# Finer output tail for the last token block, an extra half-width opening matmul, and a new SBUF home for the softmax row minimum and row sum

A Trainium2 kernel in raw Bass, reviewed for correctness before it was run.

## The reference

~~~python
import jax, jax.numpy as jnp
from jax import lax
import numpy as np
D_MODEL = 1024
BATCH = 1
SEQ = 512
DEPTH = 1
CHUNK = 64
Q_BLOCK = 2 * CHUNK
MIX_WIDTH = D_MODEL
POOL_WIDTH = MIX_WIDTH // 2
POOL_WINDOWS = (2, 4, 8, 16)
POOL_GROUP = POOL_WIDTH // len(POOL_WINDOWS)
ATTN_WIDTH = MIX_WIDTH - POOL_WIDTH
ATTN_HEADS = 8
HEAD_DIM = ATTN_WIDTH // ATTN_HEADS
IN_WIDTH = POOL_WIDTH + 3 * ATTN_WIDTH + ATTN_HEADS
PEER_HEADS = 8
PEER_KEYS = 128
PEER_EXPERTS = PEER_KEYS * PEER_KEYS
PEER_QUERY = 256
PEER_TOPK = 16
PEER_TOKEN_BLOCK = 128
EPS = 1e-6
kernel_name = "hybrid_pool_fox_peer_block"
def rms_norm(x, g):
    xf = x.astype(jnp.float32)
    y = xf * lax.rsqrt(jnp.mean(xf * xf, axis=-1, keepdims=True) + EPS)
    return (y * g.astype(jnp.float32)).astype(x.dtype)
def pool_mixer(p, w_pool, pool_scale):
    B, S, _ = p.shape
    pf = p.astype(jnp.float32)
    cs = jnp.cumsum(pf, axis=1)
    cs = jnp.concatenate([jnp.zeros_like(cs[:, :1]), cs], axis=1)
    t = jnp.arange(S)
    outs = []
    for gi, w in enumerate(POOL_WINDOWS):
        sl = slice(gi * POOL_GROUP, (gi + 1) * POOL_GROUP)
        start = jnp.maximum(t + 1 - w, 0)
        win_sum = cs[:, 1:, sl] - cs[:, start, sl]
        cnt = (t + 1 - start).astype(jnp.float32)[None, :, None]
        outs.append(win_sum / cnt - pf[:, :, sl])
    pooled = jnp.stack(outs, axis=2).astype(p.dtype)
    y = jnp.einsum('bsgc,gcd->bsgd', pooled, w_pool).reshape(B, S, POOL_WIDTH)
    return y * pool_scale
def forgetting_attention(q, k, v, log_f):
    B, S, H, Dh = q.shape
    F = jnp.cumsum(log_f, axis=1).transpose(0, 2, 1)
    scale = Dh ** -0.5
    outs = []
    for i in range(S // Q_BLOCK):
        q0 = i * Q_BLOCK
        kv_len = q0 + Q_BLOCK
        s = jnp.einsum('bqhd,bkhd->bhqk', q[:, q0:kv_len], k[:, :kv_len]).astype(jnp.float32) * scale
        s = s + F[:, :, q0:kv_len, None] - F[:, :, None, :kv_len]
        qpos = q0 + jnp.arange(Q_BLOCK)
        kpos = jnp.arange(kv_len)
        s = jnp.where(kpos[None, :] <= qpos[:, None], s, -jnp.inf)
        pr = jax.nn.softmax(s, axis=-1)
        outs.append(jnp.einsum('bhqk,bkhd->bqhd', pr.astype(v.dtype), v[:, :kv_len]))
    return jnp.concatenate(outs, axis=1)
def peer_ffn(h, w_query, sub_keys, expert_u, expert_v):
    B, S, D = h.shape
    T = B * S
    ht = h.reshape(T, D)
    q = (ht @ w_query).reshape(T, PEER_HEADS, 2, PEER_QUERY // 2)
    s1 = jnp.einsum('thc,kc->thk', q[:, :, 0], sub_keys[0]).astype(jnp.float32)
    s2 = jnp.einsum('thc,kc->thk', q[:, :, 1], sub_keys[1]).astype(jnp.float32)
    v1, i1 = lax.top_k(s1, PEER_TOPK)
    v2, i2 = lax.top_k(s2, PEER_TOPK)
    cand_s = (v1[..., :, None] + v2[..., None, :]).reshape(T, PEER_HEADS, PEER_TOPK * PEER_TOPK)
    cand_i = (i1[..., :, None] * PEER_KEYS + i2[..., None, :]).reshape(T, PEER_HEADS, PEER_TOPK * PEER_TOPK)
    top_s, top_pos = lax.top_k(cand_s, PEER_TOPK)
    expert_idx = jnp.take_along_axis(cand_i, top_pos, axis=-1)
    gates = jax.nn.softmax(top_s, axis=-1).astype(h.dtype)
    nb = T // PEER_TOKEN_BLOCK
    def block(args):
        xb, idx, g = args
        u = expert_u[idx]
        a = jax.nn.gelu(jnp.einsum('thkd,td->thk', u, xb), approximate=False)
        return jnp.einsum('thk,thkd->td', g * a, expert_v[idx])
    y = lax.map(block, (ht.reshape(nb, PEER_TOKEN_BLOCK, D),
                        expert_idx.reshape(nb, PEER_TOKEN_BLOCK, PEER_HEADS, PEER_TOPK),
                        gates.reshape(nb, PEER_TOKEN_BLOCK, PEER_HEADS, PEER_TOPK)))
    return y.reshape(B, S, D)
def setup_inputs(seed: int = 0) -> dict:
    key = jax.random.key(seed)
    ks = jax.random.split(key, 16)
    f32 = jnp.float32
    nrm = lambda k, shape, s: jax.random.normal(k, shape, f32) * s
    return {
        "x": jax.random.normal(ks[0], (BATCH, SEQ, D_MODEL), f32),
        "norm1_g": 1.0 + nrm(ks[1], (DEPTH, D_MODEL), 0.02),
        "w_in": nrm(ks[2], (DEPTH, D_MODEL, IN_WIDTH), D_MODEL ** -0.5),
        "b_forget": jax.random.uniform(ks[3], (DEPTH, ATTN_HEADS), f32, 1.0, 4.0),
        "q_norm_g": 1.0 + nrm(ks[4], (DEPTH, ATTN_HEADS, HEAD_DIM), 0.02),
        "k_norm_g": 1.0 + nrm(ks[5], (DEPTH, ATTN_HEADS, HEAD_DIM), 0.02),
        "w_pool": nrm(ks[6], (DEPTH, len(POOL_WINDOWS), POOL_GROUP, POOL_GROUP), POOL_GROUP ** -0.5),
        "pool_scale": 1.0 + nrm(ks[7], (DEPTH, POOL_WIDTH), 0.02),
        "w_out": nrm(ks[8], (DEPTH, MIX_WIDTH, D_MODEL), MIX_WIDTH ** -0.5),
        "norm2_g": 1.0 + nrm(ks[9], (DEPTH, D_MODEL), 0.02),
        "w_query": nrm(ks[10], (DEPTH, D_MODEL, PEER_HEADS * PEER_QUERY), D_MODEL ** -0.5),
        "peer_sub_keys": nrm(ks[11], (DEPTH, 2, PEER_KEYS, PEER_QUERY // 2), (PEER_QUERY // 2) ** -0.5),
        "expert_u": nrm(ks[12], (DEPTH, PEER_EXPERTS, D_MODEL), D_MODEL ** -0.5),
        "expert_v": nrm(ks[13], (DEPTH, PEER_EXPERTS, D_MODEL), PEER_HEADS ** -0.5),
    }
def reference(x, norm1_g, w_in, b_forget, q_norm_g, k_norm_g, w_pool, pool_scale, w_out,
              norm2_g, w_query, peer_sub_keys, expert_u, expert_v):
    B, S, _ = x.shape
    for l in range(DEPTH):
        h = rms_norm(x, norm1_g[l])
        z = h @ w_in[l]
        o = POOL_WIDTH
        z_pool = z[..., :o]
        q = z[..., o:o + ATTN_WIDTH].reshape(B, S, ATTN_HEADS, HEAD_DIM)
        k = z[..., o + ATTN_WIDTH:o + 2 * ATTN_WIDTH].reshape(B, S, ATTN_HEADS, HEAD_DIM)
        v = z[..., o + 2 * ATTN_WIDTH:o + 3 * ATTN_WIDTH].reshape(B, S, ATTN_HEADS, HEAD_DIM)
        f_logit = z[..., o + 3 * ATTN_WIDTH:].astype(jnp.float32) + b_forget[l].astype(jnp.float32)
        log_f = jax.nn.log_sigmoid(f_logit)
        q = rms_norm(q, q_norm_g[l])
        k = rms_norm(k, k_norm_g[l])
        y_pool = pool_mixer(z_pool, w_pool[l], pool_scale[l])
        y_attn = forgetting_attention(q, k, v, log_f).reshape(B, S, ATTN_WIDTH)
        x = x + jnp.concatenate([y_pool, y_attn], axis=-1) @ w_out[l]
        x = x + peer_ffn(rms_norm(x, norm2_g[l]), w_query[l], peer_sub_keys[l], expert_u[l], expert_v[l])
    return x
_drawn_inputs = setup_inputs
def setup_inputs(seed=0):
    import zlib
    import numpy as np
    out = dict(_drawn_inputs(seed))
    spreads = {}
    factors = {'q_norm_g': 17.762, 'k_norm_g': 17.301, 'pool_scale': 8.341, 'norm2_g': 12.949}
    for name, (base, spread) in spreads.items():
        noise = np.random.default_rng([zlib.crc32(name.encode()), seed]).standard_normal(out[name].shape)
        drawn = base * np.exp(spread * noise) if base else spread * noise
        out[name] = __import__('jax').numpy.asarray(drawn.astype(out[name].dtype))
    for name, factor in factors.items():
        out[name] = (out[name] * factor).astype(out[name].dtype)
    return out
~~~

## The kernel before

This version passed the check below.

Parts that the change does not touch are left out, as marked.

~~~python
import concourse.bass as bass
from concourse import mybir
from contextlib import ExitStack
F32 = mybir.dt.float32
F32R = mybir.dt.float32r
U32 = mybir.dt.uint32
BF16 = mybir.dt.bfloat16
ALU = mybir.AluOpType
ACT = mybir.ActivationFunctionType
AX = mybir.AxisListType
P = 128
T = 512
D = 1024
KD = D // P
TB = T // P
HEADS, DH = 8, 64
WINDOWS = (2, 4, 8, 16)
PH = 8
TOPK = 16
NKEY = 128
NCH = 128
PAD = 16
EPS = 1e-6
LOWEST = -3.0e38
VALUES = (0, 1, 2, 3)
F_W = 4
QK_W = tuple(range(5, 13))
POOL_W, OUT_W, EARLY_W = 13, 17, 25
UP_EARLY = 4
NQ = 2 * PH
QUERY_W = EARLY_W + UP_EARLY
UP_W = QUERY_W + NQ
V_W = UP_W + NCH - UP_EARLY
END_W = V_W + NCH
RAW, SPLIT = 3, 4
FIRST = P
DT = T - FIRST
DB = DT // P
ROWS = 8
PICKS = PH * TOPK
GROUP = 4
GROUPS = DT // GROUP
HALF = 64
HALVES = DT // HALF
KEPT = 2
SENT = HALVES - KEPT
HALF_GROUPS = HALF // GROUP
QUAD = 4
QUADS = NCH // QUAD
LOADS = 3
VRAW = 7
UPS_RETR, UPS_SOFT, UPS_GATE = 64, 6, 48
UP_SOFT = UP_EARLY + UPS_RETR
UP_GATE = UP_SOFT + UPS_SOFT
UP_REST = UP_GATE + UPS_GATE
CHUNK_GROUPS = GROUPS // UPS_GATE
DOTS_ROUND = 8
DOTS_RETR = 32
DOTS_WAIT, DOTS_SOFT = 5, 11
DOTS_GATE = DOTS_RETR + DOTS_SOFT
SPLITS_ON_POOL = True
PIECES = 8
ZEROS = 3
C_ID, C_MASK, C_IOTA, C_BLOCK, C_ONES, C_CNT, C_EPS = 0, 128, 256, 384, 512, 640, 704
N_CONST = 705
G1, G2, QG, KG, PS, BF = 0, 8, 16, 20, 24, 28
N_VEC = 128
def program(nc, xT, wst, vecs, consts, w_pool, keysT, uT, u, v, out):
    g_dram = nc.dram_tensor("gates_dram", (SENT, P, NCH, HALF), F32, kind="Internal").ap()
    a_dram = nc.dram_tensor("a_dram", (NCH // 2, P, 2, DT), F32, kind="Internal").ap()
    f_dram = nc.dram_tensor("forget_dram", (HEADS, T), F32, kind="Internal").ap()
    v_rows = v.rearrange("c p n -> (c p) n")
    ctx = ExitStack()
    with ctx:
        def sb(name, shape, dt=F32, where=ctx, side=None):
            return where.enter_context(nc.sbuf_tensor(name, shape, dt, side=side))
        def sem(name):
            return ctx.enter_context(nc.semaphore(name))
        cst = sb("cst", [P, N_CONST])
        vec = sb("vec", [P, N_VEC])
        keys = sb("keys", [P, 2, NKEY])
        identr = sb("identr", [P, P], F32R)
        dense = ExitStack()
        x = sb("x", [P, KD, T], F32, dense, "right")
        hh = sb("hh", [P, KD, T], F32R, dense, "right")
        hl = sb("hl", [P, KD, T], F32R, dense, "right")
        dense.close()
        late = ExitStack()
        xraw = sb("xraw", [P, VRAW - RAW, D], F32, late, "right")
        gt = [sb(f"gt{i}", [P, SENT, QUAD * HALF], F32, late, "right") for i in (1, 2)]
        wf = [sb(f"wf{i}", [P, QUAD, DT], F32, late, "right") for i in (1, 2)]
        Wh = [sb("Wh1", [P, QUAD, DT], F32R, late, "right")]
        Wl = [sb("Wl1", [P, QUAD, DT], F32R, late, "right")]
        raw = sb("raw", [P, RAW, D])
        wh = sb("wh", [P, SPLIT, D], F32R)
        wl = sb("wl", [P, SPLIT, D], F32R)
        mixers = ExitStack()
        mh = sb("mh", [P, KD, T], F32R, mixers)
        ml = sb("ml", [P, KD, T], F32R, mixers)
        rinv1 = sb("rinv1", [P, T], where=mixers)
        ev = sb("ev", [P, T], where=mixers)
        root = sb("root", [P, T], where=mixers)
        qn = sb("qn", [P, 4, T], where=mixers)
        kn = sb("kn", [P, 4, T], where=mixers)
        vs = sb("vs", [P, TB, T], where=mixers)
        pr = sb("pr", [P, 2, TB, T], where=mixers)
        pT = sb("pT", [P, 2, TB, T], where=mixers)
        fg = pT[0:HEADS, 0, :, :]
        nf = sb("nf", [P, 2, T], where=mixers)
        zc = sb("zc", [P, 2, T], where=mixers)
        sq = sb("sq", [P, 4, T], where=mixers)
        pad = sb("pad", [P, 3, PAD + T], where=mixers)
        pm = sb("pm", [P, T], where=mixers)
        newt = sb("newt", [P, T], where=mixers)
        rcol = sb("rcol", [P, TB], where=mixers)
        rmin = sb("rmin", [P, TB, 2], where=mixers)
        rsum = sb("rsum", [P, TB, 2], where=mixers)
        rrec = sb("rrec", [P, TB, 2], where=mixers)
        wp = sb("wp", [P, 4, P], where=mixers)
        mixers.close()
        ups = ExitStack()
        gbuf = sb("gbuf", [P, 2, NCH, HALF], where=ups)
        act_a = sb("act_a", [P, 2, 2, DT], where=ups)
        picked = sb("picked", [P, ROWS, D], where=ups)
        picks = sb("picks", [P, PICKS], U32, ups)
        pick_a = sb("pick_a", [P, PICKS], where=ups)
        gates = ExitStack()
        oh = sb("oh", [P, 2, 2, GROUP, P], where=gates)
        sel = sb("sel", [P, 3, TB, PH, TOPK], where=gates)
        slotT = sb("slotT", [P, 3, T], where=gates)
        junk = sb("junk", [P, D], BF16, gates)
        gates.close()
        gt.insert(0, sb("gt0", [P, SENT, QUAD * HALF], where=ups))
        wf.insert(0, sb("wf0", [P, QUAD, DT], where=ups))
        Wh.insert(0, sb("Wh0", [P, QUAD, DT], F32R, ups))
        Wl.insert(0, sb("Wl0", [P, QUAD, DT], F32R, ups))
        ups.close()
        retr = ExitStack()
        sc = sb("sc", [P, NQ, TB, NKEY], where=retr)
        qh = sb("qh", [P, 2, T], where=retr)
        sc2 = sb("sc2", [P, 4, NKEY], where=retr)
        kv = sb("kv", [P, 8, TOPK], where=retr)
        ku = sb("ku", [P, 8, TOPK], U32, where=retr)
        kf = sb("kf", [P, 8, TOPK], where=retr)
        cand = sb("cand", [P, 4, TOPK, TOPK], where=retr)
        cand2 = sb("cand2", [P, 4, TOPK * TOPK], where=retr)
        pos = sb("pos", [P, 4, TOPK], U32, where=retr)
        ab = sb("ab", [P, 2, 4, TOPK], U32, where=retr)
        abf = sb("abf", [P, 2, 4, TOPK], where=retr)
        hit = sb("hit", [P, 2, 4, TOPK, TOPK], where=retr)
        best = sb("best", [P, TB, PH, TOPK], where=retr)
        ge = sb("ge", [P, TB, PH, TOPK], where=retr)
        gs = sb("gs", [P, TB, PH], where=retr)
        gr = sb("gr", [P, TB, PH], where=retr)
        retr.close()
        y = gbuf[:, 0, :, :].rearrange("p c t -> p (c t)")
        low = [ctx.enter_context(nc.psum_tensor(f"bank{i}", [P, T], F32)) for i in range(6)]
        wide = ctx.enter_context(nc.psum_tensor("wide", [P, 2 * T], F32))
        bank = low + [wide[:, 0:T], wide[:, T:2 * T]]
        H_BANKS = (0, 3)
        GP = 2
        SS, PV = 2, 3
        S_BANK, PT_BANK = 4, 6
        GATE_BANK, IOTA_BANK = 4, 5
# ... lines 165 to 206 left out
        v_lo = sem("v_lo")
        y_done, act_copied, dve_copied = sem("y_done"), sem("act_copied"), sem("dve_copied")
        dve_done = sem("dve_done")
        stored = sem("stored")
        FREE_BANKS = 2
        BLOCKS = {1: (0, 1), 2: (2,), 3: (3,)}
        PIECES_OF = {1: ((0, 0), (0, 1), (1, 1)), 2: ((0, 2), (1, 2), (2, 2)), 3: ((0, 3), (1, 3), (2, 3), (3, 3))}
# ... lines 214 to 242 left out
        BEGUN, LEFT = (4, 5, 6), (0, 1, 7, 2, 3)
        SQ_QK, SQ_OUT = KD, 2 * KD
        POOL_HI = tuple(range(QK_W[4] + 3, OUT_W + 3)) if SPLITS_ON_POOL else ()
        def made_hi(n):
            return n + 1 - sum(m <= n for m in POOL_HI)
        def block_of(c, b, o):
            return 2 * TB * c + 2 * b + o
        def turned(c, r, o):
            return 6 * c + 2 * (r - 1) + o + 1
# ... lines 252 to 279 left out
        def _(sp):
            def load_x(i):
                sp.dma_start(x[:, 2 * i:2 * i + 2, :], xT[:, 2 * i:2 * i + 2, :]).then_inc(in_x[i], 16)
            def load_first():
                sp.dma_start(raw[:, 0, 0:T], wst[0][:, 0:T]).then_inc(in_half, 16)
                sp.dma_start(x[:, 0, :], xT[:, 0, :]).then_inc(in_row, 16)
                sp.dma_start(vec[:, :], vecs).then_inc(in_vecs, 16)
                sp.dma_start(raw[:, 0, T:], wst[0][:, T:]).then_inc(raw_in[0], 16)
                sp.dma_start(x[:, 1, :], xT[:, 1, :]).then_inc(in_x[0], 16)
                load_x(1)
            def load_quad(q):
                s, chunks = q % LOADS, slice(QUAD * q, QUAD * q + QUAD)
                if q == 0:
                    sp.wait_ge(oh_used, GROUPS)
                    sp.wait_ge(pick_ready, 1)
                    for half in range(2):
                        sp.wait_ge(gp_stored[half], 16 * PIECES * (SENT // 2))
                elif q < LOADS:
                    sp.wait_ge(w_used, V_W)
                else:
                    sp.wait_ge(W_lo, q - LOADS + 1)
                sp.dma_start(gt[s][:, :, :], g_dram[:, :, chunks, :].rearrange("h p c t -> p h (c t)"))\
                  .then_inc(gt_in[s], 16)
                for j in range(2):
                    sp.wait_ge(a_out[j], 16 * (q + 1))
                sp.dma_start(wf[s][:, :, :].rearrange("p (g c) t -> p g (c t)", g=2),
                             a_dram[2 * q:2 * q + 2].rearrange("g p c t -> p g (c t)")).then_inc(at_in[s], 16)
            def weights(n):
                if n < EARLY_W:
                    return wst[n]
                if n < QUERY_W:
                    return uT[n - EARLY_W]
                if n < UP_W:
                    return wst[EARLY_W + n - QUERY_W]
                return uT[UP_EARLY + n - UP_W] if n < V_W else v[n - V_W]
            load_first()
            for n in range(1, END_W):
                if n == 4:
                    sp.dma_start(wp[:, :, :], w_pool).then_inc(in_pool, 16)
                    sp.dma_start(keys[:, :, :], keysT).then_inc(in_keys, 16)
                c = n - V_W
                for q in range(QUADS):
                    if c == (2, 3, 5)[q] if q < LOADS else c == QUAD * q - 6:
                        load_quad(q)
                if RAW <= c < VRAW:
                    sp.wait_ge(x_free, 1)
                elif c >= VRAW and by_dve(n - VRAW):
                    sp.wait_ge(v_lo, lows(n - VRAW))
                elif c >= VRAW:
                    sp.wait_ge(w_lo, lows(n - VRAW))
                elif n >= RAW:
                    sp.wait_ge(w_lo, lows(n - RAW))
                sp.dma_start(raw_of(n), weights(n)).then_inc(landed(n)[0], 16)
                if n in (1, 2):
                    load_x(n + 1)
                if n == 2:
                    sp.dma_start(cst[:, :], consts).then_inc(in_consts, 16)
            sp.wait_ge(dve_copied, 1)
            sp.dma_start(out[0], y[:, 0:D]).then_inc(stored, 16)
            for b in range(DB):
                sp.wait_ge(act_copied, b + 1)
                sp.wait_ge(dve_copied, b + 2)
                sp.dma_start(out[1 + b], y[:, (1 + b) * D:(2 + b) * D]).then_inc(stored, 16)
            sp.wait_ge(stored, 16 * TB)
        @block.gpsimd
        def _(pool):
            for n in range(END_W):
                if n == 0:
                    pool.wait_ge(half_hi, 1)
                    pool.tensor_tensor(wl[:, 0, 0:T], raw[:, 0, 0:T], wh[:, 0, 0:T].bitcast(F32), ALU.subtract)\
                        .then_inc(half_lo, 1)
                    pool.wait_ge(w_hi, 1)
                    pool.tensor_tensor(wl[:, 0, T:], raw[:, 0, T:], wh[:, 0, T:].bitcast(F32), ALU.subtract)\
                        .then_inc(w_lo, 1)
                elif not by_dve(n):
                    if n in POOL_HI:
                        pool.wait_ge(*landed(n))
                        pool.wait_ge(w_used, n - SPLIT + 1)
                        pool.tensor_copy(wh[:, n % SPLIT, :], raw_of(n)).then_inc(pool_split, 1)
                        pool.wait_ge(pool_split, POOL_HI.index(n) + 1)
                    else:
                        pool.wait_ge(w_hi, made_hi(n))
                    pool.tensor_tensor(wl[:, n % SPLIT, :], raw_of(n), wh[:, n % SPLIT, :].bitcast(F32),
                                       ALU.subtract).then_inc(w_lo, 1)
                for j in picks_after(n):
                    if j == 0:
                        pool.wait_ge(picks_ready, 1)
                    if j >= PICKS + ROWS:
                        pool.wait_ge(first_added, j - PICKS - ROWS + 1)
                    elif j >= ROWS:
                        pool.wait_ge(dots_done, j - ROWS + 1)
                    k = j % PICKS
                    pool.indirect_dma_start(out=picked[:, j % ROWS, :], out_offset=None, in_=u if j < PICKS else v_rows,
                                            in_offset=bass.IndirectOffsetOnAxis(ap=picks[:, k:k + 1], axis=0))\
                        .then_inc(row_in[j % ROWS], 16)
        @block.scalar
        def _(act):
            split = 0
            def hi_to(last):
                nonlocal split
                while split <= min(last, END_W - 1):
# ... lines 381 to 386 left out
                    part = slice(T, D) if n == 0 else slice(0, D)
                    act.activation(wh[:, n % SPLIT, part], raw_of(n)[:, part], ACT.Copy).then_inc(w_hi, 1)
            def square(i, src):
                if i >= 4:
# ... lines 391 to 396 left out
            for what, i in in_turn:
                if what == "norm1":
                    act.wait_ge(in_half, 16)
                    act.activation(wh[:, 0, 0:T], raw[:, 0, 0:T], ACT.Copy).then_inc(half_hi, 1)
                    for k in range(KD):
                        act.wait_ge(*row_in_x(k))
                        square(k, x[:, k, :])
                        act.wait_ge(g_ready, k + 1)
                        act.activation(mh[:, k, :], zc[:, k % 2, :], ACT.Copy).then_inc(g_hi, 1)
                        if k in (0, 1, 3, 5):
                            hi_to((k + 1) // 2)
                elif what == "proj":
# ... lines 409 to 420 left out
                    elif kind(n) in ("qk", "pool"):
# ... lines 422 to 427 left out
                        if kind(n) == "qk":
                            square(SQ_QK + z, bank[bank_of(n)][:, :])
                        act.activation(zc[:, z % 2, :], bank[bank_of(n)][:, :], ACT.Copy).then_inc(zc_ready, 1)
                        if kind(n) == "qk":
                            hi_to(n + 3)
# ... lines 433 to 439 left out
                    elif kind(n) == "out":
# ... lines 441 to 443 left out
                        act.wait_ge(g_ready, KD + m + 1)
                        act.activation(mh[:, m, :], zc[:, m % 2, :], ACT.Copy).then_inc(g_hi, 1)
                elif what == "poolmix":
                    act.wait_ge(pool_prod, i + 1)
                    act.wait_ge(in_vecs, 16)
                    act.activation(hh[:, i, :], bank[SS][:, :], ACT.Copy, scale=vec[:, PS + i:PS + i + 1])\
                       .then_inc(pool_hi, 1)
                elif what == "exp":
                    c, r = i
                    for b in BLOCKS[r]:
                        for o in range(2):
                            act.wait_ge(s_masked, block_of(c, b, o) + 1)
                            act.activation(pr[:, o, b, 0:(b + 1) * P], pr[:, o, b, 0:(b + 1) * P], ACT.Exp,
                                           bias=rmin[:, b, o:o + 1], scale=-1.0, accum_out=rsum[:, b, o:o + 1])\
                               .then_inc(e_ready, 1)
                    if r == 3 and c < 3:
                        forget(2 * c + 2)
                        forget(2 * c + 3)
                elif what == "turn":
# ... lines 463 to 465 left out
                    for o in range(2):
                        from_ = bank[PT_BANK + o]
                        act.wait_ge(pt_ready, turned(c, r, o))
                        if r == 1:
                            act.activation(pT[:, o, 0, 0:2 * P], from_[:, 0:2 * P], ACT.Copy).then_inc(pt_saved, 1)
                            act.activation(pT[:, o, 1, P:2 * P], from_[:, 2 * P:3 * P], ACT.Copy).then_inc(pt_saved, 1)
                        else:
                            act.activation(pT[:, o, 0:r + 1, r * P:(r + 1) * P],
                                           from_[:, 0:(r + 1) * P].rearrange("p (k q) -> p k q", k=r + 1), ACT.Copy)\
                               .then_inc(pt_saved, 1)
                elif what == "pv":
                    act.wait_ge(pv_ready, i + 1)
                    act.activation(hh[:, 4 + i, :], bank[PV][:, :], ACT.Copy).then_inc(att_hi, 1)
                if what == "norm1":
                    hi_to(SPLIT)
# ... lines 481 to 490 left out
                if what == "norm2":
                    for k in range(KD):
# ... lines 493 to 495 left out
                        if k in (0, 3, 6):
                            hi_to(EARLY_W + 3 + k // 3)
                        act.activation(hh[:, k, :], bank[H_BANKS[k % 2]][:, :], ACT.Copy).then_inc(h_hi, 1)
                if what == "early":
                    for j in range(UP_EARLY):
# ... lines 501 to 506 left out
            act.wait_ge(in_consts, 16)
            act.activation(identr[:, :], ident, ACT.Copy).then_inc(identr_ready, 1)
            act.sem_inc(gp_used, FREE_BANKS)
            def save_scores(k):
                act.wait_ge(sc_prod, k + 1)
                act.activation(sc[:, k, :, :].rearrange("p b k -> p (b k)"), bank[S_BANK + k % 2][:, :], ACT.Copy)\
                   .then_inc(sc_saved, 1)
            for k in range(NQ):
                n = QUERY_W + k
                act.wait_ge(w_used, n + 1)
                if k >= 2:
                    act.wait_ge(sc_prod, k - 1)
                act.activation(qh[:, k % 2, :], bank[n % 2][:, :], ACT.Copy).then_inc(out_done, 1)
                hi_to(n + SPLIT)
                if k:
# ... lines 522 to 539 left out
            for a in range(2):
                act.wait_ge(tr_ready, a + 1)
                act.activation(slotT[:, a, 0:DT], bank[S_BANK + a][:, 0:DT], ACT.Copy).then_inc(tr_saved, 1)
            act.wait_ge(tr_saved, 2)
            act.activation(bank[IOTA_BANK][:, 0:P], iota, ACT.Copy).then_inc(tr_saved, 1)
            up(UP_GATE - 1)
            for j in range(UP_GATE, UP_REST):
                for g in range(CHUNK_GROUPS * (j - UP_GATE), CHUNK_GROUPS * (j - UP_GATE + 1)):
# ... lines 548 to 550 left out
                    act.wait_ge(oh_used, g + 1)
                    act.activation(gbuf[:, half % 2, :, at:at + GROUP],
                                   bank[GP + g % 2][:, :].rearrange("j (t i) -> j i t", t=GROUP), ACT.Copy)\
                       .then_inc(gp_used, 1)
                up(j)
                full, piece = divmod(CHUNK_GROUPS * (j - UP_GATE + 1) // (HALF_GROUPS // PIECES), PIECES)
                if 1 <= full <= SENT:
                    half, rows = full - 1, slice(piece * NCH // PIECES, (piece + 1) * NCH // PIECES)
                    if piece == 0:
                        act.wait_ge(gp_used, FREE_BANKS + HALF_GROUPS * full)
                    act.dma_start(g_dram[half, :, rows, :], gbuf[:, half % 2, rows, :])\
                       .then_inc(gp_stored[half % 2], 16)
            act.wait_ge(dots_done, PICKS)
            act.activation(pick_a[:, :], pick_a[:, :], ACT.Gelu).then_inc(pick_gelu, 1)
            def weights_hi(q):
                if q >= 2:
                    act.wait_ge(w_used, V_W + QUAD * (q - 1))
                act.wait_ge(wf_ready, 2 * (q + 1))
                act.activation(Wh[q % 2][:, :, :], wf[q % LOADS][:, :, :], ACT.Copy).then_inc(W_hi, 1)
            for j in range(UP_REST, NCH):
                if j == NCH - 1:
                    weights_hi(0)
                up(j)
            for q in range(1, QUADS):
                hi_to(V_W + QUAD * q)
                weights_hi(q)
            hi_to(END_W - 1)
            for b in range(DB):
                act.wait_ge(y_done, 2 * b + 1)
                act.activation(y[:, (1 + b) * D:(1 + b) * D + T], bank[2 * b][:, :], ACT.Copy).then_inc(act_copied, 1)
        @block.tensor
        def _(pe):
            def three(dst, ah, al, bh, bl, start, stop):
                pe.matmul(dst, ah, bh, start=start, stop=False)
                pe.matmul(dst, ah, bl, start=False, stop=False)
                return pe.matmul(dst, al, bh, start=False, stop=stop)
            def project(dst, s, right_h, right_l, between=None, order=range(KD), at=slice(0, T), first=0, last=KD - 1):
                for k in order:
                    if between is not None:
                        between(k)
                    done = three(dst, wh[:, s, k * P:(k + 1) * P], wl[:, s, k * P:(k + 1) * P],
                                 right_h[:, k, at], right_l[:, k, at], k == first, k == last)
                if order[-1] == last:
                    done.then_inc(w_used, 1)
            def sum_square(i, weights, start, stop):
                pe.wait_ge(sq_ready, i + 1)
                pe.matmul(bank[SS][:, :], weights, sq[:, i % 4, :], start=start, stop=stop).then_inc(sq_used, 1)
            def sum_all(used):
                pe.wait_ge(sq_used, used)
                pe.matmul(bank[SS][:, :], ones, newt[:, :], start=True, stop=True).then_inc(ss_done, 1)
            pe.wait_ge(zeroed, 1)
            for _ in range(ZEROS):
                pe.matmul(bank[PV][:, :], pm[:, 0:P], pm[:, :], start=True, stop=True)
            last_in_bank = {}
            def free_bank(n):
                if bank_of(n) in last_in_bank:
                    pe.wait_ge(*taken(last_in_bank[bank_of(n)]))
                last_in_bank[bank_of(n)] = n
            def run(what, i, inner):
                if what == "norm1":
                    for n in VALUES[:3]:
                        run("proj", n, [])
                    pe.wait_ge(in_consts, 16)
                    sum_all(KD)
                elif what == "columns":
                    pe.wait_ge(col_ready, 1)
                    for b in range(TB):
                        last = pe.transpose(bank[SS][:, b * P:(b + 1) * P], rinv1[:, b * P:(b + 1) * P], ident)
                    last.then_inc(col_prod, 1)
                elif what == "proj":
                    n, kd = i, kind(i)
                    if n != VALUES[0]:
                        pe.wait_ge(w_lo, n + 1)
                    if kd == "v":
                        pair = VALUES.index(n)
                        for kk in range(2):
                            k = 2 * pair + kk
                            pe.wait_ge(g_lo, k + 1)
                            if n == VALUES[0]:
                                pe.wait_ge(*((w_lo, 1) if kk else (half_lo, 1)))
                            for b in range(TB):
                                at, w = slice(b * P, (b + 1) * P), slice(kk * T, (kk + 1) * T)
                                last = three(bank[S_BANK + b][:, :], mh[:, k, at], ml[:, k, at],
                                             wh[:, n % SPLIT, w], wl[:, n % SPLIT, w], k == 0, k == KD - 1)
# ... lines 635 to 655 left out
                elif what == "ss":
                    pe.wait_ge(col_ready, 2)
                    if i:
                        pe.wait_ge(zc_used, i)
                    sum_square(SQ_QK + i, block_ones, True, True)
                elif what == "poolmix":
                    pe.wait_ge(zc_used, 9 + i)
                    if i:
                        pe.wait_ge(pool_lo, i)
                    else:
                        pe.wait_ge(in_pool, 16)
                    pe.matmul(bank[SS][:, :], wp[:, i, :], pm[:, :], start=True, stop=True).then_inc(pool_prod, 1)
                elif what == "score":
                    c, r = i
# ... lines 670 to 673 left out
                    else:
                        pe.wait_ge(v_saved, TB)
                    for b in BLOCKS[r]:
                        at = P if b == 1 else 0
                        for o in range(2):
                            rows = slice(DH * o, DH * o + DH)
                            last = pe.matmul(bank[S_BANK + o][:, at:at + (b + 1) * P], qn[rows, c, b * P:(b + 1) * P],
                                             kn[rows, c, 0:(b + 1) * P], start=True, stop=True)
                        last.then_inc(s_ready, 1)
                elif what == "turn":
# ... lines 684 to 694 left out
                elif what == "pv":
                    c = i
                    pe.wait_ge(pt_saved, saved(c, 3, 1))
                    if c:
                        pe.wait_ge(att_lo, c)
                    for key in range(TB):
                        for o in range(2):
                            at = slice(c * P + DH * o, c * P + DH * o + DH)
                            last = pe.matmul(bank[PV][DH * o:DH * o + DH, key * P:T], vs[:, key, at],
                                             pT[:, o, key, key * P:T], start=(key == 0), stop=(key == TB - 1))
                    last.then_inc(pv_ready, 1)
                elif what == "early":
# ... lines 707 to 719 left out
            def scores(k):
                pe.wait_ge(out_done, k + 1)
                pe.wait_ge(early_done, UP_EARLY)
                if k >= 2:
                    pe.wait_ge(sc_saved, k - 1)
                for b in range(TB):
                    last = pe.matmul(bank[S_BANK + k % 2][:, b * P:(b + 1) * P], qh[:, k % 2, b * P:(b + 1) * P],
                                     keys[:, k % 2, :], start=True, stop=True)
                last.then_inc(sc_prod, 1)
            for k in range(NQ):
# ... lines 730 to 756 left out
            def turn(a):
                for b in range(DB):
                    last = pe.transpose(bank[S_BANK + a % 2][:, b * P:(b + 1) * P],
                                        sel[:, a, 1 + b, :, :].rearrange("p h k -> p (h k)"), ident)
# ... lines 761 to 772 left out
            with pe.Fori(0, UPS_GATE // SPLIT) as it:
                for i in range(SPLIT):
                    def frames(k):
# ... lines 776 to 781 left out
                        for t in range(GROUP):
                            last = pe.matmul(bank[GP + of % 2][:, t * P:(t + 1) * P], oh[:, of % 2, 1, t, :],
                                             oh[:, of % 2, 0, t, :], start=True, stop=True)
                        last.then_inc(oh_used, 1)
                    static = UP_W + UP_GATE - UP_EARLY + i
# ... lines 787 to 802 left out
            def quad(q, s, last):
                pe.wait_ge(W_lo, q + 1)
                for c in range(QUAD):
# ... lines 806 to 811 left out
                    for b in range(DB):
                        for half in range(2):
# ... lines 814 to 816 left out
                            if end:
                                done.then_inc(y_done, 1)
                    if not end:
                        done.then_inc(w_used, 1)
# ... lines 821 to 826 left out
        def _(dve):
# ... lines 828 to 836 left out
            def fence():
                dve.wait_ge(dve_done, count)
            dve.memset(pm[:, :], 0.0).then_inc(zeroed, 1)
            for i in range(3):
                step(dve.memset(pad[:, i, 0:PAD], 0.0))
# ... lines 842 to 863 left out
            for what, i in in_turn:
# ... lines 865 to 977 left out
                elif what == "score":
# ... lines 979 to 983 left out
                    if c:
                        dve.wait_ge(pt_ready, turned(c - 1, r, 1))
                    dve.wait_ge(s_ready, TB * c + blocks[-1] + 1)
                    for o in range(2):
                        if r == 1:
# ... lines 989 to 994 left out
                    for b in blocks:
                        at, size = P if b == 1 else 0, (b + 1) * P
                        for o in range(2):
                            dve.tensor_tensor_reduce(pr[:, o, b, 0:size], bank[S_BANK + o][:, at:at + size],
                                                     nf[:, o, 0:size], 1.0, -LOWEST, ALU.add, ALU.min,
                                                     rmin[:, b, o:o + 1]).then_inc(s_masked, 1)
                elif what == "scale":
                    c, r = i
                    first, end = BLOCKS[r][0], BLOCKS[r][-1] + 1
                    dve.wait_ge(e_ready, block_of(c, end - 1, 1) + 1)
                    step(dve.reciprocal(rrec[:, first:end, :], rsum[:, first:end, :]))
                    fence()
# ... lines 1007 to 1011 left out
                elif what == "pv":
                    dve.wait_ge(att_hi, i + 1)
                    dve.tensor_tensor(hl[:, 4 + i, :], bank[PV][:, :], hh[:, 4 + i, :].bitcast(F32), ALU.subtract)\
                       .then_inc(att_lo, 1)
            def dot(j):
# ... lines 1017 to 1092 left out
            dots = 0
            for b in range(1, TB):
                for hg in range(2):
                    n = DOTS_ROUND if b > 1 else 0
# ... lines 1097 to 1099 left out
            fence()
            narrow = [P, TB * PH, TOPK]
            flat_best, flat_e = (a[:, :, :, :].rearrange("p b h k -> p (b h) k") for a in (best, ge))
            flat_s, flat_r = (a[:, :, :].rearrange("p b h -> p (b h)") for a in (gs, gr))
# ... lines 1104 to 1159 left out
                    gates_of = gbuf[:, :, QUAD * q:QUAD * q + QUAD, :].rearrange("p h c t -> p c h t")
                dve.tensor_tensor(of, gates_of, of, ALU.mult).then_inc(wf_ready, 1)
            def weights_lo(q):
                dve.wait_ge(wf_ready, 2 * (q + 1))
                dve.wait_ge(W_hi, q + 1)
                dve.tensor_tensor(Wl[q % 2][:, :, :], wf[q % LOADS][:, :, :], Wh[q % 2][:, :, :].bitcast(F32),
                                  ALU.subtract).then_inc(W_lo, 1)
            dve.wait_ge(gp_used, FREE_BANKS + GROUPS)
            for halves in ((0, SENT), (SENT, HALVES)):
                product(0, halves)
            weights_lo(0)
            for halves in ((0, SENT), (SENT, HALVES)):
                product(1, halves)
            for q in range(1, QUADS + 1):
                first = QUAD * (q - 1)
                split_lo(first + QUAD - 1)
                add_row(first)
                if q + 1 < QUADS:
                    product(q + 1, (0, SENT))
                add_row(first + 1)
                if q < QUADS:
                    weights_lo(q)
                add_row(first + 2)
                if q + 1 < QUADS:
                    product(q + 1, (SENT, HALVES))
                add_row(first + 3)
            dve.wait_ge(first_added, PICKS)
            dve.tensor_copy(y[:, 0:D], wide[:, :]).then_inc(dve_copied, 1)
            for b in range(DB):
                dve.wait_ge(y_done, 2 * b + 2)
                dve.tensor_copy(y[:, (1 + b) * D + T:(2 + b) * D], bank[2 * b + 1][:, :]).then_inc(dve_copied, 1)
_OUT = "out_dram"
def _constants(np):
    c = np.zeros((P, N_CONST), np.float32)
    p = np.arange(P)
    c[:, C_ID:C_ID + P] = np.eye(P)
    c[:, C_MASK:C_MASK + P] = np.where(p[None, :] <= p[:, None], 0.0, 1.0e30)
    c[:, C_IOTA:C_IOTA + P] = p[None, :]
    c[:, C_BLOCK:C_BLOCK + P] = p[:, None] // DH == p[None, :] // DH
    c[:, C_ONES:C_ONES + P] = 1.0
    for g, w in enumerate(WINDOWS):
        c[:, C_CNT + PAD * g:C_CNT + PAD * (g + 1)] = 1.0 / np.minimum(np.arange(PAD) + 1, w)
    c[:, C_EPS] = 1.0
    return c
def kernel(x, norm1_g, w_in, b_forget, q_norm_g, k_norm_g, w_pool, pool_scale, w_out,
           norm2_g, w_query, peer_sub_keys, expert_u, expert_v):
    import numpy as np
    import concourse.bacc as bacc
    from concourse.bass_utils import run_bass_kernel_spmd
    a = {n: np.asarray(v) for n, v in dict(x=x, n1=norm1_g, wi=w_in, bf=b_forget, qg=q_norm_g, kg=k_norm_g,
                                           wp=w_pool, ps=pool_scale, wo=w_out, n2=norm2_g, wq=w_query,
                                           sk=peer_sub_keys, u=expert_u, v=expert_v).items()}
    def column_chunks(w):
        n = w.shape[1] // P
        return w.reshape(KD, P, n, P).transpose(2, 1, 0, 3).reshape(n, P, KD * P)
    wi = a["wi"][0]
    forget = np.concatenate([wi[:, 4 * T:], np.zeros((D, P - HEADS), wi.dtype)], axis=1)
    cols = column_chunks(wi[:, :4 * T])
    values = wi[:, 3 * T:4 * T].reshape(4, 2, P, T).transpose(0, 2, 1, 3).reshape(4, P, 2 * T)
    qk = [cols[o + c] for c in range(4) for o in (4, 8)]
    wst = np.concatenate([values, column_chunks(forget), qk, cols[0:4], column_chunks(a["wo"][0]),
# ... lines 1221 to 1238 left out
    aps = [nc.dram_tensor(n, v.shape, mybir.dt.from_np(v.dtype), kind="ExternalInput").ap() for n, v in ins.items()]
    aps.append(nc.dram_tensor(_OUT, (TB, P, D), F32, kind="ExternalOutput").ap())
# ... lines 1241 to 1244 left out
~~~

## The change

The change shortens the end of the kernel. The last result bank is drained by ScalarE and VectorE together, half each, and the last output block is stored in three pieces so that each piece leaves as soon as it is copied. One more half-width matmul on zeros lengthens the TensorE warm-up. `rmin` and `rsum` move from the mixer region to a small permanent area on the right side of SBUF.

~~~diff
--- before.py
+++ after.py
@@ -59,8 +59,9 @@
 DOTS_WAIT, DOTS_SOFT = 5, 11
 DOTS_GATE = DOTS_RETR + DOTS_SOFT
 SPLITS_ON_POOL = True
 PIECES = 8
+LAST = T // 2
 ZEROS = 3
 C_ID, C_MASK, C_IOTA, C_BLOCK, C_ONES, C_CNT, C_EPS = 0, 128, 256, 384, 512, 640, 704
 N_CONST = 705
 G1, G2, QG, KG, PS, BF = 0, 8, 16, 20, 24, 28
@@ -79,8 +80,11 @@
         cst = sb("cst", [P, N_CONST])
         vec = sb("vec", [P, N_VEC])
         keys = sb("keys", [P, 2, NKEY])
         identr = sb("identr", [P, P], F32R)
+        edge = ExitStack()
+        rmin = sb("rmin", [P, TB, 2], F32, edge, "right")
+        rsum = sb("rsum", [P, TB, 2], F32, edge, "right")
         dense = ExitStack()
         x = sb("x", [P, KD, T], F32, dense, "right")
         hh = sb("hh", [P, KD, T], F32R, dense, "right")
         hl = sb("hl", [P, KD, T], F32R, dense, "right")
@@ -112,10 +116,8 @@
         pad = sb("pad", [P, 3, PAD + T], where=mixers)
         pm = sb("pm", [P, T], where=mixers)
         newt = sb("newt", [P, T], where=mixers)
         rcol = sb("rcol", [P, TB], where=mixers)
-        rmin = sb("rmin", [P, TB, 2], where=mixers)
-        rsum = sb("rsum", [P, TB, 2], where=mixers)
         rrec = sb("rrec", [P, TB, 2], where=mixers)
         wp = sb("wp", [P, 4, P], where=mixers)
         mixers.close()
         ups = ExitStack()
@@ -335,13 +337,19 @@
                 if n == 2:
                     sp.dma_start(cst[:, :], consts).then_inc(in_consts, 16)
             sp.wait_ge(dve_copied, 1)
             sp.dma_start(out[0], y[:, 0:D]).then_inc(stored, 16)
-            for b in range(DB):
+            for b in range(DB - 1):
                 sp.wait_ge(act_copied, b + 1)
                 sp.wait_ge(dve_copied, b + 2)
                 sp.dma_start(out[1 + b], y[:, (1 + b) * D:(2 + b) * D]).then_inc(stored, 16)
-            sp.wait_ge(stored, 16 * TB)
+            sp.wait_ge(act_copied, DB)
+            sp.dma_start(out[DB][:, 0:T], y[:, DB * D:DB * D + T]).then_inc(stored, 16)
+            sp.wait_ge(dve_copied, DB + 1)
+            sp.dma_start(out[DB][:, T:T + LAST], y[:, DB * D + T:DB * D + T + LAST]).then_inc(stored, 16)
+            sp.wait_ge(act_copied, DB + 1)
+            sp.dma_start(out[DB][:, T + LAST:D], y[:, DB * D + T + LAST:(DB + 1) * D]).then_inc(stored, 16)
+            sp.wait_ge(stored, 16 * (TB + 2))
         @block.gpsimd
         def _(pool):
             for n in range(END_W):
                 if n == 0:
@@ -577,8 +585,11 @@
             hi_to(END_W - 1)
             for b in range(DB):
                 act.wait_ge(y_done, 2 * b + 1)
                 act.activation(y[:, (1 + b) * D:(1 + b) * D + T], bank[2 * b][:, :], ACT.Copy).then_inc(act_copied, 1)
+            act.wait_ge(y_done, 2 * DB)
+            act.activation(y[:, DB * D + T + LAST:(DB + 1) * D], bank[2 * DB - 1][:, LAST:T], ACT.Copy)\
+               .then_inc(act_copied, 1)
         @block.tensor
         def _(pe):
             def three(dst, ah, al, bh, bl, start, stop):
                 pe.matmul(dst, ah, bh, start=start, stop=False)
@@ -600,8 +611,9 @@
                 pe.matmul(bank[SS][:, :], ones, newt[:, :], start=True, stop=True).then_inc(ss_done, 1)
             pe.wait_ge(zeroed, 1)
             for _ in range(ZEROS):
                 pe.matmul(bank[PV][:, :], pm[:, 0:P], pm[:, :], start=True, stop=True)
+            pe.matmul(bank[PV][:, 0:T // 2], pm[:, 0:P], pm[:, 0:T // 2], start=True, stop=True)
             last_in_bank = {}
             def free_bank(n):
                 if bank_of(n) in last_in_bank:
                     pe.wait_ge(*taken(last_in_bank[bank_of(n)]))
@@ -1186,9 +1198,11 @@
             dve.wait_ge(first_added, PICKS)
             dve.tensor_copy(y[:, 0:D], wide[:, :]).then_inc(dve_copied, 1)
             for b in range(DB):
                 dve.wait_ge(y_done, 2 * b + 2)
-                dve.tensor_copy(y[:, (1 + b) * D + T:(2 + b) * D], bank[2 * b + 1][:, :]).then_inc(dve_copied, 1)
+                end = LAST if b == DB - 1 else T
+                dve.tensor_copy(y[:, (1 + b) * D + T:(1 + b) * D + T + end], bank[2 * b + 1][:, 0:end])\
+                   .then_inc(dve_copied, 1)
 _OUT = "out_dram"
 def _constants(np):
     c = np.zeros((P, N_CONST), np.float32)
     p = np.arange(P)
~~~

## The check

The check is the build for the chip, then a run in the instruction-level simulator with its race detector on. The run must end, and the outputs must be finite and agree with the reference within bounds. The ways it can end:

A. it passes
B. a data race: two accesses to the same memory (SBUF, PSUM or DRAM) that nothing orders, a PSUM bank conflict among them
C. a semaphore race: a wait that different increments can meet, or an increment or clear that is not ordered with a wait and can change what the wait sees
D. deadlock or hang: instructions wait on each other for ever, whether the build finds the cycle, the simulator stops, or the run times out
E. NaN or inf turns up in an output or on the way
F. wrong values: finite, but they differ from the reference by more than the check allows
G. a read of memory that was never written or still holds another tile's data, or an access out of bounds
H. the build refuses the kernel: no space, an operand or instruction that the hardware rules do not allow, or a check of the builder such as low-precision accumulation
I. the chip stops the program with an error

## The review, before the run

**Tail counts.** DB = 3, TB = 4, LAST = 256.
- `dve_copied` gets one increment for `wide` and three in the loop. `sp.wait_ge(dve_copied, DB + 1)` therefore asks for 4 of 4.
- `act_copied` gets three in the loop and one after it. The waits ask for 3 and then 4.
- SP issues 1 + 2 + 3 = 6 stores, which gives 96 = `16 * (TB + 2)`.
- Each of these semaphores has one producing queue, and `stored` is waited only at its full total. No hang or ambiguous wait was found.

**Tail addresses.** ACT fills `y[3D : 3D+512]`, DVE fills `[3D+512 : 3D+768]`, and ACT fills `[3D+768 : 4D]`. The pieces are disjoint and complete, and the three stores use the same bounds. `bank[2 * DB - 1]` is bank 5, the same bank as DVE's `bank[2 * b + 1]` at b = 2. The values are right.

**`y` over `gbuf`.** ACT now writes a strip that DVE used to write. ACT has already waited on `wf_ready` for every quad in `weights_hi`, so the DVE reads of those gates are behind it. The earlier ACT copies into `y` rely on the same order.

**PSUM bank 5 at the end.** This place deserves the least trust. Before the change the engines were split by whole bank: ACT drained `bank[2 * b]` and DVE drained `bank[2 * b + 1]`. Now DVE reads `bank[5][:, 0:256]` after `dve.wait_ge(y_done, 2 * b + 2)`, which is 6. ACT reads `bank[2 * DB - 1][:, LAST:T]` after `act.wait_ge(y_done, 2 * DB)`, also 6.

Both waits are met by the same PE increment. ACT does not wait on `dve_copied`, and DVE does not wait on `act_copied`. All 128 partitions are read by both engines, so every quadrant is shared.

The columns are disjoint, but the unit that matters is the bank. The Trainium skill's "PSUM — Partial Sum Buffer" page says that ScalarE and VectorE touching one bank and quadrant at once collide, two reads included, even at disjoint columns.

The overlap in time is real. Bank 4 becomes ready one increment earlier, and ACT spends about (172 + 512)/1.2 = 570 ns copying it. Bank 5's last accumulation runs meanwhile. ACT then starts its half close to when DVE starts its own, and each half lasts a few hundred nanoseconds.

Elsewhere the visible code keeps this discipline. At `pv`, DVE waits `att_hi` before reading the bank that ACT read. The score banks (4, 5) are read by DVE and the transpose banks (6, 7) by ACT. The new tail is the only visible place where two engines read one bank unordered. What remains open is whether the detector counts two reads as a bank conflict.

**PE against bank 5.** `y_done` = 6 comes from the last matmul, so no PE write is in flight when either engine reads.

**Warm-up matmul.** It follows `pe.wait_ge(zeroed, 1)`, reads zeroed `pm` and writes half of bank 3 with `start=True`. It sits in PE order with the three before it, so later reuse of `pm` and bank 3 is ordered as before. Safe.

**`rmin` and `rsum`.** These are 32 bytes each, now held for the whole kernel. `dense` and `late` are both 49152 bytes and both shift by 64, so x/xraw and the other overlays keep their match. The left peak is `ups`, about 177952 bytes. With the right side the total is about 227168, against 229376 in 224 KiB. Any reserved scratch is set in lines not shown, so a small build risk remains. `wp` and `rrec` slide by 64 bytes but still lie under `slotT`. No writer, reader or wait of the two tensors changes in the visible code.

**Numerics.** Plain copies only; the arithmetic is unchanged.

Chances: A 0.41, B 0.50, C 0.01, D 0.01, E 0.005, F 0.015, G 0.01, H 0.035, I 0.005.

Forecast: B

## The result

The version failed with a data race.

~~~text
PsumBankConflict: PSUM bank conflict (core 0): Activation READ(bank5) and the earlier DVE READ(bank5) both use PSUM bank 5, partitions 0-31, and nothing orders them: the earlier instruction is DVE instruction #1451 and engine Activation is only synchronized with DVE instructions through #1443. Two engines may not access one 2048-byte PSUM bank within the same 32-partition quadrant at the same time, reads included and whether or not their bytes overlap (here partitions 0-127 on DVE and 0-127 on Activation): the bank is one single-ported RAM per partition and the hardware does not arbitrate. On trn2 the NEFF runs to completion and NRT reports TRAINIUM_NC_ERROR_TYPE_PSUM_COLLISION (NRT_EXEC_COMPLETED_WITH_ERR, code 1004), a colliding read can return corrupted data and a colliding Activation or DVE write is mostly dropped; measured for every pairing of a PE write, an Activation read or write and a DVE read or write in one block, clean across quadrants and across banks. Order the two with a semaphore wait, or put them on different banks. (neuron-cc's scheduler fences such pairs, in a pass concourse does not run; Tile serializes the accesses to each PSUM bank.)
Prior Instruction I-9738 : DVE TensorCopy wait:S[y_done]>=6 out=[dt.float32@gbuf_set+3584:[[16384, 128], [1, 256]]] in=[dt.float32@bank5_set:[[512, 128], [1, 256]]]  update:S[dve_copied]++1
Current Instruction I-4509 : ACT Activation wait:S[y_done]>=6 out=[dt.float32@gbuf_set+3840:[[16384, 128], [1, 256]]] in=[dt.float32@bank5_set+256:[[512, 128], [1, 256]], 0, 1, 0] func=ActivationFunctionType.Copy  update:S[act_copied]++1
~~~

## The repair

A later version passed the same check. Against the failing version:

~~~diff
--- before.py
+++ after.py
@@ -54,19 +54,18 @@
 UP_GATE = UP_SOFT + UPS_SOFT
 UP_REST = UP_GATE + UPS_GATE
 CHUNK_GROUPS = GROUPS // UPS_GATE
 DOTS_ROUND = 8
 DOTS_RETR = 32
 DOTS_WAIT, DOTS_SOFT = 5, 11
 DOTS_GATE = DOTS_RETR + DOTS_SOFT
 SPLITS_ON_POOL = True
 PIECES = 8
-LAST = T // 2
 ZEROS = 3
 C_ID, C_MASK, C_IOTA, C_BLOCK, C_ONES, C_CNT, C_EPS = 0, 128, 256, 384, 512, 640, 704
 N_CONST = 705
 G1, G2, QG, KG, PS, BF = 0, 8, 16, 20, 24, 28
 N_VEC = 128
 def program(nc, xT, wst, vecs, consts, w_pool, keysT, uT, u, v, out):
     g_dram = nc.dram_tensor("gates_dram", (SENT, P, NCH, HALF), F32, kind="Internal").ap()
     a_dram = nc.dram_tensor("a_dram", (NCH // 2, P, 2, DT), F32, kind="Internal").ap()
     f_dram = nc.dram_tensor("forget_dram", (HEADS, T), F32, kind="Internal").ap()
@@ -333,28 +332,26 @@
                     sp.wait_ge(w_lo, lows(n - RAW))
                 sp.dma_start(raw_of(n), weights(n)).then_inc(landed(n)[0], 16)
                 if n in (1, 2):
                     load_x(n + 1)
                 if n == 2:
                     sp.dma_start(cst[:, :], consts).then_inc(in_consts, 16)
             sp.wait_ge(dve_copied, 1)
             sp.dma_start(out[0], y[:, 0:D]).then_inc(stored, 16)
             for b in range(DB - 1):
+                sp.wait_ge(dve_copied, b + 2)
                 sp.wait_ge(act_copied, b + 1)
-                sp.wait_ge(dve_copied, b + 2)
                 sp.dma_start(out[1 + b], y[:, (1 + b) * D:(2 + b) * D]).then_inc(stored, 16)
+            sp.wait_ge(dve_copied, DB + 1)
+            sp.dma_start(out[DB][:, 0:T], y[:, DB * D:DB * D + T]).then_inc(stored, 16)
             sp.wait_ge(act_copied, DB)
-            sp.dma_start(out[DB][:, 0:T], y[:, DB * D:DB * D + T]).then_inc(stored, 16)
-            sp.wait_ge(dve_copied, DB + 1)
-            sp.dma_start(out[DB][:, T:T + LAST], y[:, DB * D + T:DB * D + T + LAST]).then_inc(stored, 16)
-            sp.wait_ge(act_copied, DB + 1)
-            sp.dma_start(out[DB][:, T + LAST:D], y[:, DB * D + T + LAST:(DB + 1) * D]).then_inc(stored, 16)
-            sp.wait_ge(stored, 16 * (TB + 2))
+            sp.dma_start(out[DB][:, T:D], y[:, DB * D + T:(DB + 1) * D]).then_inc(stored, 16)
+            sp.wait_ge(stored, 16 * (TB + 1))
         @block.gpsimd
         def _(pool):
             for n in range(END_W):
                 if n == 0:
                     pool.wait_ge(half_hi, 1)
                     pool.tensor_tensor(wl[:, 0, 0:T], raw[:, 0, 0:T], wh[:, 0, 0:T].bitcast(F32), ALU.subtract)\
                         .then_inc(half_lo, 1)
                     pool.wait_ge(w_hi, 1)
                     pool.tensor_tensor(wl[:, 0, T:], raw[:, 0, T:], wh[:, 0, T:].bitcast(F32), ALU.subtract)\
@@ -578,23 +575,20 @@
             for j in range(UP_REST, NCH):
                 if j == NCH - 1:
                     weights_hi(0)
                 up(j)
             for q in range(1, QUADS):
                 hi_to(V_W + QUAD * q)
                 weights_hi(q)
             hi_to(END_W - 1)
             for b in range(DB):
-                act.wait_ge(y_done, 2 * b + 1)
-                act.activation(y[:, (1 + b) * D:(1 + b) * D + T], bank[2 * b][:, :], ACT.Copy).then_inc(act_copied, 1)
-            act.wait_ge(y_done, 2 * DB)
-            act.activation(y[:, DB * D + T + LAST:(DB + 1) * D], bank[2 * DB - 1][:, LAST:T], ACT.Copy)\
-               .then_inc(act_copied, 1)
+                act.wait_ge(y_done, 2 * b + 2)
+                act.activation(y[:, (1 + b) * D + T:(2 + b) * D], bank[2 * b + 1][:, :], ACT.Copy).then_inc(act_copied, 1)
         @block.tensor
         def _(pe):
             def three(dst, ah, al, bh, bl, start, stop):
                 pe.matmul(dst, ah, bh, start=start, stop=False)
                 pe.matmul(dst, ah, bl, start=False, stop=False)
                 return pe.matmul(dst, al, bh, start=False, stop=stop)
             def project(dst, s, right_h, right_l, between=None, order=range(KD), at=slice(0, T), first=0, last=KD - 1):
                 for k in order:
                     if between is not None:
@@ -1192,22 +1186,20 @@
                 if q < QUADS:
                     weights_lo(q)
                 add_row(first + 2)
                 if q + 1 < QUADS:
                     product(q + 1, (SENT, HALVES))
                 add_row(first + 3)
             dve.wait_ge(first_added, PICKS)
             dve.tensor_copy(y[:, 0:D], wide[:, :]).then_inc(dve_copied, 1)
             for b in range(DB):
-                dve.wait_ge(y_done, 2 * b + 2)
-                end = LAST if b == DB - 1 else T
-                dve.tensor_copy(y[:, (1 + b) * D + T:(1 + b) * D + T + end], bank[2 * b + 1][:, 0:end])\
-                   .then_inc(dve_copied, 1)
+                dve.wait_ge(y_done, 2 * b + 1)
+                dve.tensor_copy(y[:, (1 + b) * D:(1 + b) * D + T], bank[2 * b][:, :]).then_inc(dve_copied, 1)
 _OUT = "out_dram"
 def _constants(np):
     c = np.zeros((P, N_CONST), np.float32)
     p = np.arange(P)
     c[:, C_ID:C_ID + P] = np.eye(P)
     c[:, C_MASK:C_MASK + P] = np.where(p[None, :] <= p[:, None], 0.0, 1.0e30)
     c[:, C_IOTA:C_IOTA + P] = p[None, :]
     c[:, C_BLOCK:C_BLOCK + P] = p[:, None] // DH == p[None, :] // DH
     c[:, C_ONES:C_ONES + P] = 1.0
~~~

## Which parts matter

Each of these was run through the same check:

- only the part of the repair at lines 342 to 351 (from `sp.wait_ge(act_copied, b + 1)`) of the failing version: failed with a data race, as before
- only the part of the repair at lines 587 to 591 (from `act.wait_ge(y_done, 2 * b + 1)`) of the failing version: failed with a data race, as before
- only the part of the repair at lines 1201 to 1204 (from `dve.wait_ge(y_done, 2 * b + 2)`) of the failing version: failed with a data race, as before
- the repair without its part at lines 63 to 63 (from `LAST = T // 2`) of the failing version: passed the check

## Why

**The fault.** The change splits the drain of the last result bank between two engines. With `DB = 3`, VectorE's trip b = 2 sets `end = LAST` = 256 and copies `bank[2 * b + 1][:, 0:end]`, which is columns 0 to 255 of bank 5. ScalarE's added copy reads `bank[2 * DB - 1][:, LAST:T]`, which is columns 256 to 511 of bank 5. Both cover 128 partitions, so they share every 32-partition quadrant.

The waits order each reader behind TensorE, not behind the other reader. VectorE waits `dve.wait_ge(y_done, 2 * b + 2)`, which is 6, and ScalarE waits `act.wait_ge(y_done, 2 * DB)`, also 6. The same increment releases both. In the tail ScalarE does not wait on `dve_copied`, and VectorE does not wait on `act_copied`.

The tool names this pair. Both instructions carry `wait:S[y_done]>=6`, one with input `bank5_set` and 256 columns, the other with `bank5_set+256` and 256 columns. ScalarE is synchronized with DVE only through #1443, and the VectorE read is #1451. The disjoint columns do not help, because the rule goes by bank and quadrant.

Before the change each bank had one reader at the tail: ScalarE took `bank[2 * b]` and VectorE took `bank[2 * b + 1]`. That version passed.

**The repair.** ScalarE now copies only banks 1, 3 and 5, and VectorE copies `wide` and then only banks 0, 2 and 4. Bank 5 has one reader, ScalarE, behind `y_done` of 6. No bank is drained by both engines, so this is a cure and not a silencing of the check.

The last block is stored in two pieces. The left half waits for `dve_copied` of 4, the right half for `act_copied` of 3. The stores are 1 + 2 + 2 = 5, matching `16 * (TB + 1)`.

**What the part runs show.**
- The SP part alone still fails with a data race. It leaves both bank 5 reads as they were.
- The ScalarE part alone fails with a data race. By the code, ScalarE then copies the odd banks while VectorE still copies them too.
- The VectorE part alone fails with a data race. By the code, VectorE then copies banks 0, 2 and 4, which ScalarE also copies.
- Leaving `LAST = T // 2` in place passes, so deleting that line is only tidying.

The ScalarE, VectorE and SP parts together therefore suffice. No run leaves out just one of those three. By reading, the SP part is needed with the other two for a different reason: the failing version's SP waits for `act_copied` of `DB + 1` = 4, and the repaired ScalarE increments it only three times, so that wait could never be met (not run).

**What has nothing to do with it.** The extra half-width matmul and the new place of `rmin` and `rsum` stay in the repaired version, which passes. Swapping which engine takes the even banks is not what cures it, since the earlier split by whole bank passed with the roles the other way round. The order of the two waits inside the SP loop does not matter either, as both must be met before the store.

**A smaller edit (not run).** Adding `act.wait_ge(dve_copied, DB + 1)` before ScalarE's extra copy would order the two reads, but it would put the halves one after the other and remove the gain of splitting them.

**Not settled.** The message for each single-part run is not printed, so which banks those runs reported is read from the code.

## On a chip

Yes, it can do harm whenever the two reads overlap in time, and one increment releases both. The Trainium skill's page "PSUM — Partial Sum Buffer" reports ScalarE read against VectorE read on one bank and quadrant, at disjoint columns too, as raising the collision error (status 1004), with colliding readers mostly getting wrong data. That rests on the skill page and on the tool message; this kernel was not run on a chip.

## The review in hindsight

The review found the fault and chose the right letter. The deciding step was to put numbers into both waits, "which is 6" and "also 6", and then to note: "Both waits are met by the same PE increment. ACT does not wait on `dve_copied`, and DVE does not wait on `act_copied`." It also judged the pair by bank and quadrant instead of by columns, and compared it with the old split by whole bank.

Its counts for `dve_copied`, `act_copied` and `stored` are right for the failing version. Its finding that the warm-up matmul and the move of `rmin` and `rsum` are harmless agrees with the repaired version, which keeps the matmul and the move and passes.

What it left open about bank 5 was "whether the detector counts two reads as a bank conflict". It does, in so many words: "reads included and whether or not their bytes overlap". That doubt likely accounts for most of the 0.41 given to a pass.

## What to carry to other kernels

When a drain of PSUM is split between ScalarE and VectorE, split it by whole banks or by 32-partition quadrants, not by columns of one bank. Two engines that wait for the same value of a producer's semaphore are ordered behind the producer but not against each other, and on one bank and quadrant even two reads need that order. After such a split, list the accesses to each bank and quadrant, writes included, and look for an order between every two of them on different engines.
